# Fusing the expert u and v tables into one gathered row, with a new SBUF layout for the gather and dense phases

A Trainium2 kernel in raw Bass, reviewed for correctness before it was run.

## The reference

~~~python
import jax, jax.numpy as jnp
from jax import lax
import numpy as np
D_MODEL = 1024
BATCH = 1
SEQ = 512
DEPTH = 1
DEC_BATCH = 8
DEC_SEQ = 16
PAST_LEN = 256
CHUNK = 64
Q_BLOCK = 128
EPS = 1e-6
FOX_HEADS = 8
FOX_HEAD_DIM = 64
FOX_WIDTH = FOX_HEADS * FOX_HEAD_DIM
FORGET_BIAS_INIT = 2.0
MLA_HEADS = 8
MLA_NOPE_DIM = 64
MLA_ROPE_DIM = 32
MLA_V_DIM = 64
MLA_Q_LORA = 256
MLA_KV_LORA = 128
MLA_WIDTH = MLA_HEADS * MLA_V_DIM
ROPE_BASE = 10000.0
MIX_WIDTH = FOX_WIDTH + MLA_WIDTH
OFF_FQ = 0
OFF_FK = OFF_FQ + FOX_WIDTH
OFF_FV = OFF_FK + FOX_WIDTH
OFF_FF = OFF_FV + FOX_WIDTH
OFF_CQ = OFF_FF + FOX_HEADS
OFF_CKV = OFF_CQ + MLA_Q_LORA
OFF_KR = OFF_CKV + MLA_KV_LORA
IN_WIDTH = OFF_KR + MLA_ROPE_DIM
PEER_HEADS = 8
PEER_N_KEYS = 128
PEER_EXPERTS = PEER_N_KEYS * PEER_N_KEYS
PEER_KEY_DIM = 256
PEER_HALF = PEER_KEY_DIM // 2
PEER_TOPK = 16
PEER_TOK_BLOCK = 128
kernel_name = "fox_mla_peer_streaming_step"
F32 = jnp.float32
def _rmsnorm(x, g):
    xf = x.astype(F32)
    y = xf * lax.rsqrt(jnp.mean(xf * xf, axis=-1, keepdims=True) + EPS)
    return (y * g.astype(F32)).astype(x.dtype)
def _rope(x, pos):
    half = x.shape[-1] // 2
    inv = ROPE_BASE ** (-jnp.arange(half, dtype=F32) / half)
    ang = pos.astype(F32)[:, None] * inv[None, :]
    shape = (1, pos.shape[0]) + (1,) * (x.ndim - 3) + (half,)
    cos = jnp.cos(ang).reshape(shape)
    sin = jnp.sin(ang).reshape(shape)
    xf = x.astype(F32)
    x1, x2 = xf[..., :half], xf[..., half:]
    return jnp.concatenate([x1 * cos - x2 * sin, x1 * sin + x2 * cos], axis=-1).astype(x.dtype)
def _attend(q, k, v, q_pos, k_pos, c_q, c_k, chunk_causal):
    scale = q.shape[-1] ** -0.5
    s = jnp.einsum('bqhd,bkhd->bhqk', q, k, preferred_element_type=F32) * scale
    if c_q is not None:
        s = s + (jnp.transpose(c_q, (0, 2, 1))[..., :, None]
                 - jnp.transpose(c_k, (0, 2, 1))[..., None, :])
    if chunk_causal:
        mask = (k_pos[None, :] // CHUNK) <= (q_pos[:, None] // CHUNK)
    else:
        mask = k_pos[None, :] <= q_pos[:, None]
    s = jnp.where(mask, s, -jnp.inf)
    p = jax.nn.softmax(s, axis=-1)
    return jnp.einsum('bhqk,bkhd->bqhd', p.astype(v.dtype), v)
def _sweep(q, k, v, pos, c, chunk_causal):
    B, S = q.shape[0], q.shape[1]
    nb = S // Q_BLOCK
    def one(i):
        start = i * Q_BLOCK
        qb = lax.dynamic_slice_in_dim(q, start, Q_BLOCK, 1)
        pb = lax.dynamic_slice_in_dim(pos, start, Q_BLOCK, 0)
        cb = None if c is None else lax.dynamic_slice_in_dim(c, start, Q_BLOCK, 1)
        return _attend(qb, k, v, pb, pos, cb, c, chunk_causal)
    out = lax.map(one, jnp.arange(nb))
    return jnp.moveaxis(out, 0, 1).reshape(B, S, out.shape[-2], out.shape[-1])
def _peer(h, w_pq, sub_keys, peer_u, peer_v):
    T, D = h.shape
    pad = (-T) % PEER_TOK_BLOCK
    blocks = jnp.pad(h, ((0, pad), (0, 0))).reshape(-1, PEER_TOK_BLOCK, D)
    def one(xb):
        q = (xb @ w_pq).reshape(PEER_TOK_BLOCK, PEER_HEADS, PEER_KEY_DIM).astype(F32)
        q = q * lax.rsqrt(jnp.mean(q * q, axis=-1, keepdims=True) + EPS)
        s1 = jnp.einsum('thd,hnd->thn', q[..., :PEER_HALF], sub_keys[0].astype(F32))
        s2 = jnp.einsum('thd,hnd->thn', q[..., PEER_HALF:], sub_keys[1].astype(F32))
        v1, i1 = lax.top_k(s1, PEER_TOPK)
        v2, i2 = lax.top_k(s2, PEER_TOPK)
        cand = (v1[..., :, None] + v2[..., None, :]).reshape(PEER_TOK_BLOCK, PEER_HEADS, PEER_TOPK * PEER_TOPK)
        sv, si = lax.top_k(cand, PEER_TOPK)
        e = (jnp.take_along_axis(i1, si // PEER_TOPK, axis=-1) * PEER_N_KEYS
             + jnp.take_along_axis(i2, si % PEER_TOPK, axis=-1))
        g = jax.nn.softmax(sv, axis=-1).reshape(PEER_TOK_BLOCK, PEER_HEADS * PEER_TOPK)
        e = e.reshape(PEER_TOK_BLOCK, PEER_HEADS * PEER_TOPK)
        a = jnp.einsum('tkd,td->tk', peer_u[e], xb, preferred_element_type=F32)
        act = (jax.nn.gelu(a, approximate=False) * g).astype(peer_v.dtype)
        return jnp.einsum('tk,tkd->td', act, peer_v[e])
    out = lax.map(one, blocks).reshape(-1, D)
    return out[:T]
def _layer(x, pos, past, g_mix, w_in, b_f, g_q, w_uq, g_kv, w_ukv, w_o, g_ffn,
           w_pq, sub_keys, peer_u, peer_v):
    B, S, D = x.shape
    h = _rmsnorm(x, g_mix)
    z = h @ w_in
    fq = z[..., OFF_FQ:OFF_FK].reshape(B, S, FOX_HEADS, FOX_HEAD_DIM)
    fk = z[..., OFF_FK:OFF_FV].reshape(B, S, FOX_HEADS, FOX_HEAD_DIM)
    fv = z[..., OFF_FV:OFF_FF].reshape(B, S, FOX_HEADS, FOX_HEAD_DIM)
    flogf = jax.nn.log_sigmoid(z[..., OFF_FF:OFF_CQ].astype(F32) + b_f.astype(F32))
    cq = _rmsnorm(z[..., OFF_CQ:OFF_CKV], g_q)
    q = (cq @ w_uq).reshape(B, S, MLA_HEADS, MLA_NOPE_DIM + MLA_ROPE_DIM)
    q = jnp.concatenate([q[..., :MLA_NOPE_DIM], _rope(q[..., MLA_NOPE_DIM:], pos)], axis=-1)
    ckv = _rmsnorm(z[..., OFF_CKV:OFF_KR], g_kv)
    krope = _rope(z[..., OFF_KR:IN_WIDTH], pos)
    new_state = (fk, fv, flogf, ckv, krope)
    if past is None:
        fk_all, fv_all, logf_all, ckv_all, kr_all = new_state
        k_pos = pos
    else:
        pk, pv, plf, pckv, pkr = past
        fk_all = jnp.concatenate([pk, fk.astype(pk.dtype)], axis=1)
        fv_all = jnp.concatenate([pv, fv.astype(pv.dtype)], axis=1)
        logf_all = jnp.concatenate([plf.astype(F32), flogf], axis=1)
        ckv_all = jnp.concatenate([pckv, ckv.astype(pckv.dtype)], axis=1)
        kr_all = jnp.concatenate([pkr, krope.astype(pkr.dtype)], axis=1)
        k_pos = jnp.arange(pk.shape[1] + S, dtype=jnp.int32)
    L = fk_all.shape[1]
    c_all = jnp.cumsum(logf_all.astype(F32), axis=1)
    kv = (ckv_all @ w_ukv).reshape(B, L, MLA_HEADS, MLA_NOPE_DIM + MLA_V_DIM)
    mk = jnp.concatenate([kv[..., :MLA_NOPE_DIM],
                          jnp.broadcast_to(kr_all[:, :, None, :], (B, L, MLA_HEADS, MLA_ROPE_DIM)).astype(kv.dtype)],
                         axis=-1)
    mv = kv[..., MLA_NOPE_DIM:]
    if past is None:
        fo = _sweep(fq, fk_all, fv_all, pos, c_all, False)
        mo = _sweep(q, mk, mv, pos, None, True)
    else:
        fo = _attend(fq, fk_all, fv_all, pos, k_pos, c_all[:, L - S:], c_all, False)
        mo = _attend(q, mk, mv, pos, k_pos, None, None, True)
    o = jnp.concatenate([fo.reshape(B, S, FOX_WIDTH), mo.reshape(B, S, MLA_WIDTH).astype(fo.dtype)], axis=-1) @ w_o
    x = x + o
    h2 = _rmsnorm(x, g_ffn)
    x = x + _peer(h2.reshape(B * S, D), w_pq, sub_keys, peer_u, peer_v).reshape(B, S, D)
    return x, new_state
def setup_inputs(seed: int = 0) -> dict:
    key = jax.random.key(seed)
    ks = jax.random.split(key, 24)
    n = jax.random.normal
    D = D_MODEL
    return {
        "x_prompt": n(ks[0], (BATCH, SEQ, D), F32),
        "x_sample": n(ks[1], (DEC_BATCH, DEC_SEQ, D), F32),
        "cache_fox_k": n(ks[2], (DEPTH, DEC_BATCH, PAST_LEN, FOX_HEADS, FOX_HEAD_DIM), F32),
        "cache_fox_v": n(ks[3], (DEPTH, DEC_BATCH, PAST_LEN, FOX_HEADS, FOX_HEAD_DIM), F32),
        "cache_fox_logf": jax.nn.log_sigmoid(FORGET_BIAS_INIT + n(ks[4], (DEPTH, DEC_BATCH, PAST_LEN, FOX_HEADS), F32)),
        "cache_mla_ckv": n(ks[5], (DEPTH, DEC_BATCH, PAST_LEN, MLA_KV_LORA), F32),
        "cache_mla_krope": n(ks[6], (DEPTH, DEC_BATCH, PAST_LEN, MLA_ROPE_DIM), F32),
        "g_mix": 1.0 + 0.02 * n(ks[7], (DEPTH, D), F32),
        "w_in": n(ks[8], (DEPTH, D, IN_WIDTH), F32) * D ** -0.5,
        "b_f": FORGET_BIAS_INIT + 0.1 * n(ks[9], (DEPTH, FOX_HEADS), F32),
        "g_q": 1.0 + 0.02 * n(ks[10], (DEPTH, MLA_Q_LORA), F32),
        "w_uq": n(ks[11], (DEPTH, MLA_Q_LORA, MLA_HEADS * (MLA_NOPE_DIM + MLA_ROPE_DIM)), F32) * MLA_Q_LORA ** -0.5,
        "g_kv": 1.0 + 0.02 * n(ks[12], (DEPTH, MLA_KV_LORA), F32),
        "w_ukv": n(ks[13], (DEPTH, MLA_KV_LORA, MLA_HEADS * (MLA_NOPE_DIM + MLA_V_DIM)), F32) * MLA_KV_LORA ** -0.5,
        "w_o": n(ks[14], (DEPTH, MIX_WIDTH, D), F32) * MIX_WIDTH ** -0.5,
        "g_ffn": 1.0 + 0.02 * n(ks[15], (DEPTH, D), F32),
        "w_pq": n(ks[16], (DEPTH, D, PEER_HEADS * PEER_KEY_DIM), F32) * D ** -0.5,
        "peer_sub_keys": n(ks[17], (DEPTH, 2, PEER_HEADS, PEER_N_KEYS, PEER_HALF), F32) * PEER_HALF ** -0.5,
        "peer_u": n(ks[18], (DEPTH, PEER_EXPERTS, D), F32) * D ** -0.5,
        "peer_v": n(ks[19], (DEPTH, PEER_EXPERTS, D), F32) * PEER_HEADS ** -0.5,
        "g_final": 1.0 + 0.02 * n(ks[20], (D,), F32),
    }
def reference(x_prompt, x_sample, cache_fox_k, cache_fox_v, cache_fox_logf, cache_mla_ckv,
              cache_mla_krope, g_mix, w_in, b_f, g_q, w_uq, g_kv, w_ukv, w_o, g_ffn, w_pq,
              peer_sub_keys, peer_u, peer_v, g_final):
    pos_p = jnp.arange(x_prompt.shape[1], dtype=jnp.int32)
    past_len = cache_fox_k.shape[2]
    pos_s = past_len + jnp.arange(x_sample.shape[1], dtype=jnp.int32)
    yp, ys = x_prompt, x_sample
    st_p, st_s = [], []
    for l in range(DEPTH):
        lw = (g_mix[l], w_in[l], b_f[l], g_q[l], w_uq[l], g_kv[l], w_ukv[l], w_o[l], g_ffn[l],
              w_pq[l], peer_sub_keys[l], peer_u[l], peer_v[l])
        yp, new_p = _layer(yp, pos_p, None, *lw)
        past = (cache_fox_k[l], cache_fox_v[l], cache_fox_logf[l], cache_mla_ckv[l], cache_mla_krope[l])
        ys, new_s = _layer(ys, pos_s, past, *lw)
        st_p.append(new_p)
        st_s.append(new_s)
    y_prompt = _rmsnorm(yp, g_final)
    y_sample = _rmsnorm(ys, g_final)
    p_fox_k = jnp.stack([s[0] for s in st_p])
    p_fox_v = jnp.stack([s[1] for s in st_p])
    p_fox_logf = jnp.stack([s[2] for s in st_p])
    p_mla_ckv = jnp.stack([s[3] for s in st_p])
    p_mla_krope = jnp.stack([s[4] for s in st_p])
    s_fox_k = jnp.stack([s[0] for s in st_s])
    s_fox_v = jnp.stack([s[1] for s in st_s])
    s_fox_logf = jnp.stack([s[2] for s in st_s])
    s_mla_ckv = jnp.stack([s[3] for s in st_s])
    s_mla_krope = jnp.stack([s[4] for s in st_s])
    return (y_prompt, y_sample, p_fox_k, p_fox_v, p_fox_logf, p_mla_ckv, p_mla_krope,
            s_fox_k, s_fox_v, s_fox_logf, s_mla_ckv, s_mla_krope)
_drawn_inputs = setup_inputs
def setup_inputs(seed=0):
    import zlib
    import numpy as np
    out = dict(_drawn_inputs(seed))
    spreads = {}
    factors = {'g_mix': 2.823, 'g_q': 6.605, 'g_kv': 3.053, 'g_final': 8.645, 'g_ffn': 5.769}
    for name, (base, spread) in spreads.items():
        noise = np.random.default_rng([zlib.crc32(name.encode()), seed]).standard_normal(out[name].shape)
        drawn = base * np.exp(spread * noise) if base else spread * noise
        out[name] = __import__('jax').numpy.asarray(drawn.astype(out[name].dtype))
    for name, factor in factors.items():
        out[name] = (out[name] * factor).astype(out[name].dtype)
    return out
~~~

## The kernel before

This version passed the check below.

Parts that the change does not touch are left out, as marked.

~~~python
from contextlib import ExitStack
import numpy as np
import concourse.bass as bass
from concourse import mybir
F32 = mybir.dt.float32
F32R = mybir.dt.float32r
BF16 = mybir.dt.bfloat16
U32 = mybir.dt.uint32
ALU = mybir.AluOpType
ACT = mybir.ActivationFunctionType
AX = mybir.AxisListType
P = 128
D = 1024
KD = D // P
SEQ, DB, DS, PAST = 512, 8, 16, 256
TP = SEQ // P
T = TP + 1
NT = T * P
FH, HD = 8, 64
MH, NOPE, ROPE, VD = 8, 64, 32, 64
QL, KVL = 256, 128
L = PAST + DS
R_FF, R_CQ, R_CKV, R_KR = 0, FH, FH + QL, FH + QL + KVL
RW = R_KR + ROPE
FOX_SCALE = float(HD) ** -0.5
MLA_SCALE = float(NOPE + ROPE) ** -0.5
PH, NK, TK = 8, 128, 16
SEL = PH * TK
HALF = TK // 2
CAND = HALF * TK + HALF
EPS = 1e-6
NEG = -1e30
GROUP = 2
TD = 3
NTD = TD * P
TG = T - TD
BLOCKS = NK
PER = 4
GI = SEL // (PER * GROUP)
assert TG * GI * PER == BLOCKS
CHUNK = 32
CHUNKS = NTD // CHUNK
QUERY_ORDER = [("queries", 0), ("scores", 0), ("queries", 1), ("scores", 1)] + [
    (step, h + n) for h in range(2, PH, 2) for step in ("queries", "scores") for n in range(2)]
PARTS = 4
PART = CHUNK // PARTS
LAST_ORDER = [*range(TD, T), *range(TD)]
def peer_step_kernel(nc, t_in, t_out):
# ... lines 49 to 58 left out
    with ExitStack() as ctx:
        def sem(name):
            return ctx.enter_context(nc.semaphore(name))
# ... lines 62 to 152 left out
        h2_at = l1.at
        h2 = l1("h2", [P, T, D])
        gfin = l1("gfin", [P, D])
        gate = l1("gate", [P, T, SEL])
        eidx = l1("eidx", [P, TG * SEL], U32)
        iota = l1("iota", [P, NK])
        gsum = l1("gsum", [P, 2, T * PH])
        ix = l1("ix", [P, PER, GROUP], U32)
        e_at = l1.at
        e1 = l1("e1", [P, T, SEL])
        e2 = l1("e2", [P, T, SEL])
        gap = l1("gap", [P, T, SEL])
        g_at = l1.at
        gffn = l1("gffn", [P, D])
        h2T = l1("h2T", [P, KD, NT])
        wpq = l1("wpq", [P, 2, KD, 2 * P])
        assert l1.at <= a_at
        l2 = Region(a_at)
        w_o = l2("w_o", [P, 8, D])
        assert l2.at <= a_at + 4 * MH * (NT + SEQ)
        top_at = end - 2 * 4 * KD * NTD
        hd = Region(top_at)
        hh = hd("hh", [P, KD, NTD], F32R)
        hl = hd("hl", [P, KD, NTD], F32R)
        l3 = Region(a_at)
        pq = l3("pq", [P, 2, 2, NT])
        pq2 = l3("pq2", [P, 2, 2, NT])
        keysT = l3("keysT", [P, 2 * PH, NK])
        scb = l3("scb", [P, 2, T, 2, NK])
        rt = l3("rt", [P, 2, 8])
        rs = l3("rs", [P, 2, 8])
        sr = l3("sr", [P, 2, T, 2, NK])
        cand_at = l3.at
        cand = l3("cand", [P, 2, T, CAND])
        candr = l3("candr", [P, 2, T, CAND])
        onehot = l3("onehot", [P, 2, T, TK, TK])
        onehot2 = Region(cand_at)("onehot2", [P, 2, T, TK, TK])
        assert TK * TK <= 2 * CAND
        v16 = l3("v16", [P, 2, T, 2, TK])
        i16 = l3("i16", [P, 2, T, 2, TK], U32)
# ... lines 193 to 197 left out
        outer = l3("outer", [P, 2, T, TK], U32)
        assert l3.at <= top_at
        k9 = Region(g_at)
        i1T = k9("i1T", [P, NTD])
        i2T = k9("i2T", [P, NTD])
        gT = k9("gT", [P, NTD])
        bsel = k9("bsel", [P, PARTS, PART, NK])
        asel = k9("asel", [P, PARTS, PART, NK])
        stage = k9("stage", [P, 2, NK, CHUNK])
        assert k9.at <= top_at
        gbuf = Region(h2_at)("gbuf", [P, 2, CHUNKS, PER, CHUNK])
        assert TD * D >= 2 * PER * NTD
        z0 = Region(e_at)
        dots = z0("dots", [P, PER, GROUP])
        gelu = z0("gelu", [P, PER, GROUP])
        wts = z0("wts", [P, PER, GROUP])
        zero = z0("zero", [P, 512], F32R)
        actv = z0("actv", [P, 2, NTD])
        assert z0.at <= g_at
        k10 = Region(g_at)
        vbuf = k10("vbuf", [P, PER, GROUP, D])
        v_at = k10.at
        vb = k10("vb", [P, PER, D])
        vl = Region(v_at)("vl", [P, PER, D], F32R)
        vh = k10("vh", [P, 2, D], F32R)
        ga = k10("ga", [P, 2, NTD])
        acth = k10("acth", [P, 2, NTD], F32R)
        actl = k10("actl", [P, 2, NTD], F32R)
        k10 = Region(max(k9.at, k10.at))
        u_at = k10.at
        ub = k10("ub", [P, PER, KD, P])
        ul = Region(u_at)("ul", [P, PER, KD, P], F32R)
        uh = k10("uh", [P, 2, KD, P], F32R)
        ubuf = k10("ubuf", [P, PER, GROUP, D])
        assert k10.at <= top_at
        k11 = Region(g_at)
        yout = k11("yout", [P, T, D])
        spill = nc.dram_tensor("gate_matrix", [CHUNKS, P, NK, CHUNK], F32, kind="Internal").ap()
        ps = ctx.enter_context(nc.psum_tensor("ps", [P, 8, 512], F32))
        x_loaded, first_loaded = [sem("x_loaded0"), sem("x_loaded1")], sem("first_loaded")
        c_loaded, wr_loaded, wk_loaded, wv_loaded, wq_loaded, wu_loaded = (
            sem(n) for n in ("c_loaded", "wr_loaded", "wk_loaded", "wv_loaded", "wq_loaded", "wu_loaded"))
        squares, meansq, rms_ready, h_ready = (sem(n) for n in ("squares", "meansq", "rms_ready", "h_ready"))
        h_hi_ready, h_split, w_hi_ready, w_split = (
            sem(n) for n in ("h_hi_ready", "h_split", "w_hi_ready", "w_split"))
        proj_done, proj_copied = sem("proj_done"), sem("proj_copied")
        ss_ready, rt_ready, ff_abs, ff_log, rows_ready = (
# ... lines 245 to 266 left out
        asel_ones, asel_ready, bsel_ready = sem("asel_ones"), sem("asel_ready"), sem("bsel_ready")
        sel_used, g_copied, g_stored = sem("sel_used"), sem("g_copied"), sem("g_stored")
        stage_free, bank_free, dense_open = sem("stage_free"), sem("bank_free"), sem("dense_open")
        ub_loaded = [sem(f"ub_loaded{k}") for k in range(PER)]
        vb_loaded = [sem(f"vb_loaded{k}") for k in range(PER)]
        gb_loaded = sem("gb_loaded")
        uh_ready, vh_ready, ul_ready, vl_ready = sem("uh_ready"), sem("vh_ready"), sem("ul_ready"), sem("vl_ready")
        a_done, ga_ready, act_ready, acth_ready, actl_ready, av_done = (
            sem(n) for n in ("a_done", "ga_ready", "act_ready", "acth_ready", "actl_ready", "av_done"))
        g_used, dense_done = sem("g_used"), sem("dense_done")
        ix_ready, eidx_ready = sem("ix_ready"), sem("eidx_ready")
        onehot_ready, decoded, decode_chain = sem("onehot_ready"), sem("decoded"), sem("decode_chain")
        u_loaded = [sem(f"u_loaded{k}") for k in range(PER)]
        v_loaded = [sem(f"v_loaded{k}") for k in range(PER)]
        dots_done, gelu_done, acc_done, y_link = sem("dots_done"), sem("gelu_done"), sem("acc_done"), sem("y_link")
        sum_ready = sem("sum_ready")
        ss3_ready, rt4_ready, y_ready, y_stored = (
            sem(n) for n in ("ss3_ready", "rt4_ready", "y_ready", "y_stored"))
        act_chain, dve_chain, dve_loop, pool_chain = (
            sem(n) for n in ("act_chain", "dve_chain", "dve_loop", "pool_chain"))
        wait_carrier = sem("wait_carrier")
        UNITS, SAMPLES = 64, 2 * DB
        plan = []
        for m in range(UNITS):
            plan.append(("prompt", m))
            plan += [("sample", k) for k in range(SAMPLES) if 8 + 7 * k // 2 == m + 1]
        ALL = len(plan)
        assert ALL == UNITS + SAMPLES
        place = {unit_: n for n, unit_ in enumerate(plan)}
        def is_prompt(n):
# ... lines 297 to 310 left out
        def _(sp):
# ... lines 312 to 314 left out
            for n in range(2):
                k = slice(n * KD // 2, (n + 1) * KD // 2)
                ld(hT[:, k], t_in["xT"][:, k]).then_inc(x_loaded[n], 16)
            ld(wr[:], t_in["wr"]).then_inc(wr_loaded, 16)
            for dst, name in ((ident, "ident"), (c_rope, "c_rope"), (c_rrow, "c_rrow"),
                              (cb, "cb"), (bfb, "bfb"), (gq, "gq"), (gkv, "gkv")):
                ld(dst[:], t_in[name]).then_inc(c_loaded, 16)
            ld(selh[0:96], t_in["selh"]).then_inc(c_loaded, 16)
            ld(selb[0:DB * FH], t_in["selb"]).then_inc(c_loaded, 16)
            ld(wk[:], t_in["wk"]).then_inc(wk_loaded, 16)
            for dst, name in ((w_uq, "w_uq"), (w_uk, "w_uk"), (w_uv, "w_uv")):
                ld(dst[:], t_in[name]).then_inc(wu_loaded, 16)
            ld(w_ukT[0:NOPE], t_in["w_ukT"]).then_inc(wu_loaded, 16)
            sp.wait_ge(meansq, 1)
# ... lines 329 to 343 left out
            for b in range(DB):
                ld(lfs[b * FH:(b + 1) * FH, PAST:L], new_logf[b], allow_slow_non_contiguous=True).then_inc(lfs_loaded, 16)
            def load_batch(b):
                s = b % 2
# ... lines 348 to 352 left out
                q = batch_loaded[s]
                new = slice(SEQ + b * DS, SEQ + (b + 1) * DS)
                ld(kTs[:, s, :, 0:PAST], t_in["past_k"][b]).then_inc(q, 16)
                ld(vs[:, s], t_in["past_v"][b].rearrange("(j p) c -> p j c", p=P)).then_inc(q, 16)
# ... lines 357 to 362 left out
            for b in range(DB):
                if b >= 2 and batch_read(b - 3 if b > 2 else 0) <= mla_read < batch_read(b - 2):
                    sp.wait_ge(pv_done, mla_read)
                    ld(w_o[:], t_in["w_o"]).then_inc(wo_loaded, 16)
# ... lines 367 to 369 left out
            sp.wait_ge(lat_copied, 1)
            ld(x2[:], t_in["xr"].rearrange("(t p) c -> p t c", p=P)).then_inc(late_loaded, 16)
            ld(gffn[:], t_in["gffn"]).then_inc(late_loaded, 16)
            ld(gfin[:], t_in["gfin"]).then_inc(late_loaded, 16)
            ld(iota[:], t_in["iota"]).then_inc(late_loaded, 16)
            for h in range(PH):
                if h >= 2:
                    sp.wait_ge(pq_done, h - 1)
                ld(wpq[:, h % 2], t_in["wpq"][h]).then_inc(wpq_loaded[h % 2], 16)
                if h == 1:
                    sp.wait_ge(out_done, T)
                    ld(keysT[:], t_in["keysT"]).then_inc(late_loaded, 16)
            def load_u(block, slot):
                ld(ub[:, slot].rearrange("p k e -> p (k e)"),
                   t_in["peer_uT"][block].rearrange("a p k -> p (a k)")).then_inc(ub_loaded[slot], 16)
            sp.wait_ge(eidx_ready, 1)
            load_u(slice(0, 1), 0)
            sp.sem_inc(stage_free, 2)
            with sp.Fori(0, CHUNKS) as c:
                sp.wait_ge(g_copied, (c + 1) * CHUNK // 4)
                ld(spill[bass.ds(c, 1)].rearrange("a p k t -> p (a k t)"),
                   stage[:, bass.ds(c % 2, 1)].rearrange("p a k t -> p (a k t)")).then_inc(g_stored, 16)
                sp.wait_ge(g_stored, 16 * c + 16)
                sp.sem_inc(stage_free, 1)
            sp.wait_ge(g_stored, 16 * CHUNKS)
            sp.wait_ge(sel_used, NTD + CHUNK)
            with sp.Fori(0, TG) as t:
                with sp.Fori(0, GI) as j:
                    i = t * GI + j
                    sp.wait_ge(g_used, i + 1)
                    for q in range(4):
                        cs = slice(q * CHUNKS // 4, (q + 1) * CHUNKS // 4)
                        ld(gbuf[:, bass.ds(i % 2, 1), cs].rearrange("p a c k t -> p (a c) (k t)"),
                           spill[cs, :, bass.ds(i * PER, PER), :].rearrange("c p k t -> p c (k t)")).then_inc(gb_loaded, 16)
                    for s in range(PER):
                        n = i * PER + s
                        sp.wait_ge(a_done, n + 1)
                        load_u(bass.ds((n + 1) % BLOCKS, 1), (s + 1) % PER)
                        sp.wait_ge(av_done, n + 1)
                        ld(vb[:, s], t_in["peer_v"][bass.ds(n * P, P), :]).then_inc(vb_loaded[s], 16)
            sp.wait_ge(ub_loaded[0], 16 * (BLOCKS // PER + 1))
            for u, t in enumerate(LAST_ORDER):
                sp.wait_ge(y_ready, u + 1)
                ld(t_out["y"][t * P:(t + 1) * P], yout[:, t]).then_inc(y_stored, 16)
            sp.wait_ge(y_stored, 16 * T)
        @block.gpsimd
        def _(pool):
            links = [0]
            def link(ins):
                links[0] += 1
                ins.then_inc(pool_chain, 1)
                pool.wait_ge(pool_chain, links[0])
# ... lines 422 to 429 left out
            for c in range(4):
                for hh in range(2):
                    rows = slice(64 * hh, 64 * hh + 64)
                    nc.gpsimd.tensor_copy(qbd[rows, c, :, 2 * c + hh, :],
                                          fqT[rows, c, SEQ:NT].rearrange("p (b q) -> p b q", b=DB)).then_inc(qbd_ready, 1)
                    pool.wait_ge(qbd_ready, 2 * c + hh + 1)
            for b in range(DB):
                s = b % 2
                new = slice(b * DS, (b + 1) * DS)
                if b == 0:
                    pool.wait_ge(state_stored, 16 * 5)
                    pool.wait_ge(qs_ready, 3)
                    pool.wait_ge(mk_copied, 8)
                    pool.wait_ge(tr_copied, 10)
                if b >= 2:
                    pool.wait_ge(pv_done, batch_read(b - 2))
                for i, (dst, src) in enumerate(((kTs[:, s, :, PAST:L], kT[:, :, SEQ + b * DS:SEQ + (b + 1) * DS]),
                                                (ckTs[:, s, PAST:L], zT[:, TP, 2, new]),
                                                (krTs[64:96, s, PAST:L], zT[64:96, TP, 3, new]))):
                    nc.gpsimd.tensor_copy(dst, src).then_inc(new_keys, 1)
                    pool.wait_ge(new_keys, 3 * b + i + 1)
            def gather(dst, table, slot, e, done):
                nc.gpsimd.indirect_dma_start(
                    out=dst[:, slot, e, :], out_offset=None, in_=t_in[table],
                    in_offset=bass.IndirectOffsetOnAxis(ix[:, slot, e:e + 1], 0),
                    bounds_check=NK * NK - 1, oob_is_err=True).then_inc(done[slot], 16)
            DECODE_LINKS = 8
            def decode(pair, parts):
                done = [0]
                def decode_step(ins):
                    done[0] += 1
                    ins.then_inc(decode_chain, 1)
                    pool.wait_ge(decode_chain, pair * DECODE_LINKS + done[0])
                    pool.sem_inc(wait_carrier, 1)
                for c, oh, dst in parts:
                    pool.wait_ge(onehot_ready, pair * 2 + (1 if c else 2))
                    pool.sem_inc(wait_carrier, 1)
                    x = both(oh)
# ... lines 468 to 471 left out
                    for s in range(2):
                        ins = nc.gpsimd.tensor_tensor(dst[:, :, bass.ds((pair * 2 + s) * TK, TK)],
                                                      oh[:, s, :, :, 0], oh[:, s, :, :, 1], ALU.add)
                    ins.then_inc(decoded, 1)
            with pool.Fori(0, PH // 2 - 1) as pair:
                decode(pair, ((1, onehot2, e2), (0, onehot, e1)))
            decode(PH // 2 - 1, ((1, onehot2, e2),))
            pool.wait_ge(eidx_ready, 1)
            for s in range(PER):
                nc.gpsimd.tensor_copy(ix[:, s], eidx[:, s * GROUP:(s + 1) * GROUP]).then_inc(ix_ready, 1)
            pool.wait_ge(ix_ready, PER)
            for s in range(PER):
                for e in range(GROUP):
                    gather(ubuf, "peer_u", s, e, u_loaded)
            pool.wait_ge(selT_copied, 3)
            with pool.Fori(0, CHUNKS) as c:
                for q in range(PARTS):
                    pool.wait_ge(asel_ones, PARTS * c + q + 1)
                    pool.sem_inc(wait_carrier, 1)
                    nc.gpsimd.tensor_tensor(
                        asel[:, q], asel[:, q],
                        gT[:, bass.ds(c * CHUNK + q * PART, PART)].unsqueeze(2).broadcast_to([P, PART, NK]),
                        ALU.mult).then_inc(asel_ready, 1)
            pool.wait_ge(g_stored, 16 * CHUNKS)
            pool.wait_ge(sel_used, NTD + CHUNK)
            for s in range(PER):
                for e in range(GROUP):
                    gather(vbuf, "peer_v", s, e, v_loaded)
            with pool.Fori(1, TG * GI) as i:
                for s in range(PER):
                    n = i * PER + s
                    pool.wait_ge(acc_done, n + 1)
                    pool.sem_inc(wait_carrier, 1)
                    nc.gpsimd.tensor_copy(ix[:, s], eidx[:, bass.ds(n * GROUP, GROUP)]).then_inc(ix_ready, 1)
                    pool.wait_ge(ix_ready, n + 1)
                    pool.sem_inc(wait_carrier, 1)
                    for e in range(GROUP):
                        gather(ubuf, "peer_u", s, e, u_loaded)
                    for e in range(GROUP):
                        gather(vbuf, "peer_v", s, e, v_loaded)
        @block.scalar
        def _(act):
            links = [0]
            A = nc.scalar.activation
            def link(ins):
                links[0] += 1
                ins.then_inc(act_chain, 1)
                act.wait_ge(act_chain, links[0])
            for k in range(KD):
                if k % (KD // 2) == 0:
                    act.wait_ge(x_loaded[k // (KD // 2)], 16)
                A(sq[:, k], hT[:, k], ACT.Square).then_inc(squares, 1)
# ... lines 524 to 645 left out
            for u, dst in enumerate((gT, i1T, i2T)):
                act.wait_ge(selT_done, u + 1)
                A(dst[:], ps[:, u, 0:NTD], ACT.Copy).then_inc(selT_copied, 1)
            act.wait_ge(selT_copied, 3)
            act.sem_inc(bank_free, CHUNK // 4)
# ... lines 651 to 662 left out
            with act.Fori(0, TG) as t:
                with act.Fori(0, GI) as j:
                    i = t * GI + j
                    for s in range(PER):
                        n, nxt = i * PER + s, (s + 1) % PER
                        act.wait_ge(vb_loaded[s], 16 * i + 16)
                        act.wait_ge(av_done, n + 3)
                        A(vh[:, s % 2], vb[:, s], ACT.Copy).then_inc(vh_ready, 1)
                        act.wait_ge(ub_loaded[nxt], 16 * i + (32 if nxt == 0 else 16))
                        act.wait_ge(a_done, n + 3)
# ... lines 673 to 689 left out
        def _(pe):
# ... lines 691 to 753 left out
            for u in range(12):
                if u >= 4:
                    pe.wait_ge(mk_copied, u - 3)
                if u < 8:
                    mm(ps[0:NOPE, u % 4], w_uk[:, u], zT[:, 0:TP, 2, :], start=True, stop=True).then_inc(mk_done, 1)
                else:
                    mm(ps[:, u % 4], zT[:, u - 8, 2, :], w_uv[:], start=True, stop=True).then_inc(mk_done, 1)
            for h in range(MH):
                last = mm(ps[:, 4 + h // 4, (h % 4) * P:(h % 4 + 1) * P], w_ukT[0:NOPE, h], qmT[0:NOPE, h, SEQ:NT],
# ... lines 763 to 765 left out
            def scores(n):
# ... lines 767 to 774 left out
                if is_prompt(n):
# ... lines 776 to 778 left out
                    if kind == 0:
                        rows = slice(64 * hh, 64 * hh + 64)
                        mm(bank[:, 0:nk], fqT[rows, c, i * P:(i + 1) * P], kT[rows, c, 0:nk], start=True, stop=False)
                        mm(bank[:, 0:nk], selh[0:96, h], nc3[0:96, 0:nk], start=False, stop=False)
                        mm(diag, identb, fmask, start=False, stop=True).then_inc(s_done, 1)
                    else:
                        mm(bank[:, 0:nk], qmT[0:96, h, i * P:(i + 1) * P], kmT[0:96, h, 0:nk], start=True, stop=False)
                        mm(diag, identb, mmask, start=False, stop=True).then_inc(s_done, 1)
                    return
                b, kind = divmod(plan[n][1], 2)
                s = b % 2
                if kind == 0:
# ... lines 791 to 798 left out
                    mm(bank[:, 0:L], selb[0:64, b], ncS[0:64], start=False, stop=False)
                    mm(bank[:, PAST:L], identb, nmask, start=False, stop=True).then_inc(s_done, 1)
                else:
                    mm(bank[:, 0:L], qps[:, b].rearrange("p h q -> p (h q)"), ckTs[:, s], start=True, stop=False)
                    mm(bank[:, 0:L], qrs[64:96, b].rearrange("p h q -> p (h q)"), krTs[64:96, s],
                       start=False, stop=True).then_inc(s_done, 1)
            def transpose_probabilities(n):
                pe.wait_ge(p_ready, n + 1)
# ... lines 807 to 927 left out
            for u, src in enumerate((gate, e1, e2)):
                if u == 1:
                    pe.wait_ge(eidx_ready, 1)
                for t in range(TD):
                    last = tr(ps[:, u, t * P:(t + 1) * P], src[:, t], ident[:])
# ... lines 933 to 949 left out
            for b in range(2 * TD):
                mm(ps[:, b], zero[:, 0:P], zero[:], start=True, stop=False, skip_group_check=True)
            def values_block(s, done, last_block=False):
                for d in range(TD):
                    for n, (a, v) in enumerate(((acth[:, s % 2], vh[:, s % 2]), (acth[:, s % 2], vl[:, s]),
# ... lines 955 to 958 left out
                    if last_block or d == TD - 1:
                        ins.then_inc(done, 1)
            pe.sem_inc(a_done, 3)
            pe.sem_inc(av_done, 3)
# ... lines 963 to 981 left out
        def _(dve):
            V = nc.vector
            links = [0]
            def link(ins):
                links[0] += 1
                ins.then_inc(dve_chain, 1)
                dve.wait_ge(dve_chain, links[0])
            def low_part(low, full, high, high_ready, count, done):
                dve.wait_ge(high_ready, count)
                V.tensor_tensor(low, full, high.bitcast(F32), ALU.subtract).then_inc(done, 1)
            V.memset(krl[:], 0.0)
            V.memset(nc3[:], 0.0)
# ... lines 994 to 1066 left out
            def row_max(n):
                dve.wait_ge(s_done, n + 1)
                V.tensor_reduce(small[:, 32 + n % 4:33 + n % 4], ps[:, n % 3, 0:keys_of(n)], AX.X, ALU.max,
                                negate=True).then_inc(max_ready, 1)
            def normalise(n):
                dve.wait_ge(exp_done, n + 1)
                q = small[:, 36 + n % 4:37 + n % 4]
                link(V.reciprocal(q, q))
                pr = prob[:, n % 4, 0:keys_of(n)]
                V.tensor_scalar(pr, pr, q, None, ALU.mult).then_inc(p_ready, 1)
            def copy_out(n):
                dve.wait_ge(pv_done, n + 1)
# ... lines 1079 to 1118 left out
            LINKS = 18
            dve.sem_inc(decoded, 2)
            def head_pair(pair):
                q = [0]
                def step(ins):
# ... lines 1124 to 1126 left out
                    dve.sem_inc(wait_carrier, 1)
                def top16(src, rest, val, idx, read=None):
                    for a, v in zip(src, val):
                        ins = V.max(v[:, 0:8], a)
# ... lines 1131 to 1168 left out
                V.tensor_scalar(hi[:], ci[:], 4, None, ALU.logical_shift_right)
                step(V.tensor_scalar(lo[:], ci[:], TK - 1, None, ALU.bitwise_and))
                step(V.scalar_tensor_tensor(out=outer[:], in0=ci[:], scalar=float(HALF * TK), in1=lo[:],
                                            op0=ALU.is_ge, op1=ALU.mult))
# ... lines 1173 to 1185 left out
                dve.sem_inc(wait_carrier, 1)
                assert q[0] == LINKS, q[0]
            with dve.Fori(0, PH // 2 - 1) as pair:
                head_pair(pair)
# ... lines 1190 to 1202 left out
            dve.wait_ge(decoded, 2 + PH - 1)
            V.scalar_tensor_tensor(out=eidx[:].rearrange("p (t k) -> p t k", t=TG), in0=e1[:, TD:T], scalar=float(NK),
                                   in1=e2[:, TD:T], op0=ALU.mult, op1=ALU.add).then_inc(eidx_ready, 1)
            dve.wait_ge(selT_copied, 3)
            part = [P, PART, NK]
            keys = iota[:].unsqueeze(1).broadcast_to(part)
            with dve.Fori(0, CHUNKS) as c:
                for q in range(PARTS):
                    cols = lambda x: x[:, bass.ds(c * CHUNK + q * PART, PART)].unsqueeze(2).broadcast_to(part)
                    dve.wait_ge(sel_used, c * CHUNK + q * PART + PART)
                    V.tensor_tensor(asel[:, q], keys, cols(i1T), ALU.is_equal).then_inc(asel_ones, 1)
# ... lines 1214 to 1216 left out
            dve.wait_ge(g_stored, 16 * CHUNKS)
            for zeros in (zero[:], acth[:, 1], actl[:, 1], vh[:, 1], vl[:, PER - 1]):
                V.memset(zeros.bitcast(F32), 0.0).then_inc(dense_open, 1)
            dve.wait_ge(dense_open, 5)
            for first, count in ((actl_ready, 1), (vl_ready, 1), (g_used, 2), (ga_ready, 2), (acc_done, PER)):
                dve.sem_inc(first, count)
            XL = PER * GROUP
            with dve.Fori(0, TG) as t:
                row = lambda x: x[:, bass.ds(t + TD, 1), :].rearrange("p a k -> p (a k)")
                with dve.Fori(0, GI) as j:
                    i = t * GI + j
                    q = [0]
                    def chained(ins):
                        q[0] += 1
                        ins.then_inc(y_link, 1)
                        dve.wait_ge(y_link, i * XL + q[0])
                    for s in range(PER):
                        n, slot, nxt = i * PER + s, s % 2, (s + 1) % PER
                        dve.wait_ge(u_loaded[s], 16 * GROUP * i + 16 * GROUP)
                        for e in range(GROUP):
                            ins = V.scalar_tensor_tensor(out=ubuf[:, s, e], in0=ubuf[:, s, e], scalar=1.0, in1=row(h2),
                                                         op0=ALU.mult, op1=ALU.mult, accum_out=dots[:, s, e:e + 1])
                        ins.then_inc(dots_done, 1)
                        low_part(vl[:, s], vb[:, s], vh[:, slot], vh_ready, n + 1, vl_ready)
                        low_part(ul[:, nxt], ub[:, nxt], uh[:, nxt % 2], uh_ready, n + 2, ul_ready)
                        if s == 0:
                            dve.wait_ge(gb_loaded, 64 * i + 64)
                        dve.wait_ge(ga_ready, n + 3)
                        V.tensor_tensor(actv[:, slot].rearrange("p (c t) -> p c t", c=CHUNKS),
                                        ga[:, slot].rearrange("p (c t) -> p c t", c=CHUNKS),
                                        gbuf[:, bass.ds(i % 2, 1), :, s, :].rearrange("p a c t -> p (a c) t"), ALU.mult).then_inc(act_ready, 1)
                        dve.wait_ge(gelu_done, n + 1)
                        chained(V.tensor_tensor(wts[:, s], gelu[:, s],
                                                gate[:].rearrange("p t k -> p (t k)")[:, bass.ds(TD * SEL + n * GROUP, GROUP)],
                                                ALU.mult))
                        low_part(actl[:, slot], actv[:, slot], acth[:, slot], acth_ready, n + 1, actl_ready)
                        if s == PER - 1:
                            dve.wait_ge(actl_ready, n + 2)
                            dve.sem_inc(g_used, 1)
                        dve.wait_ge(v_loaded[s], 16 * GROUP * i + 16 * GROUP)
                        for e in range(GROUP):
                            ins = V.scalar_tensor_tensor(out=row(x2), in0=vbuf[:, s, e], scalar=wts[:, s, e:e + 1],
                                                         in1=row(x2), op0=ALU.mult, op1=ALU.add)
                            if e < GROUP - 1:
                                chained(ins)
                        ins.then_inc(acc_done, 1)
                        dve.wait_ge(acc_done, n + 1 + PER)
                    assert q[0] == XL
            def scale_rows(t):
                link(V.reciprocal(small[:, 50 + t:51 + t], small[:, 45 + t:46 + t]))
                V.scalar_tensor_tensor(out=yout[:, t], in0=x2[:, t], scalar=small[:, 50 + t:51 + t], in1=gfin[:],
                                       op0=ALU.mult, op1=ALU.mult).then_inc(y_ready, 1)
            for t in LAST_ORDER[:TG]:
                V.scalar_tensor_tensor(out=yout[:, t], in0=x2[:, t], scalar=1.0, in1=x2[:, t], op0=ALU.mult, op1=ALU.mult,
                                       accum_out=small[:, 40 + t:41 + t]).then_inc(ss3_ready, 1)
            for u, t in enumerate(LAST_ORDER[:TG]):
                dve.wait_ge(rt4_ready, u + 1)
                scale_rows(t)
            for t in range(TD):
                dve.wait_ge(dense_done, t + 1)
                V.tensor_tensor(x2[:, t], x2[:, t], ps[:, 2 * t:2 * t + 2].rearrange("p a b -> p (a b)"), ALU.add).then_inc(sum_ready, 1)
            dve.wait_ge(sum_ready, TD)
            dve.wait_ge(rt4_ready, TG + 1)
            for t in range(TD):
                scale_rows(t)
def _rope_tables():
    half = ROPE // 2
    inv = (np.float32(10000.0) ** (-np.arange(half, dtype=np.float32) / np.float32(half))).astype(np.float32)
    pos = np.concatenate([np.arange(SEQ), np.tile(PAST + np.arange(DS), DB)]).astype(np.float32)
    ang = pos[:, None] * inv[None, :]
    return np.cos(ang).astype(np.float32), np.sin(ang).astype(np.float32)
def _constants():
    cos, sin = _rope_tables()
    j = np.arange(P) % 32
    sign = np.where(j < 16, -1.0, 1.0).astype(np.float32)[:, None]
    c_rope = np.stack([cos.T[j % 16], sin.T[j % 16] * sign], 1) * np.float32(MLA_SCALE)
    c_rrow = np.stack([cos, sin]).reshape(2, T, P, 16).transpose(2, 0, 1, 3)
    selh = np.zeros((3, 32, FH, P), mybir.dt.np(BF16))
    selh[:, np.arange(FH), np.arange(FH)] = 1
    selb = np.zeros((DB, FH, DB, FH, DS), np.float32)
    for b in range(DB):
        for h in range(FH):
            selb[b, h, b, h] = 1
    q, k = np.arange(P)[:, None], np.arange(P)[None]
    fmask = np.where(k <= q, 0, NEG)
    mmask = np.where(k // 64 <= q // 64, 0, NEG)
    nmask = np.where(np.arange(DS)[None] <= q % DS, 0, NEG)
    cb = np.concatenate([np.eye(P), fmask, mmask, nmask], 1).astype(mybir.dt.np(BF16))
    return {"ident": np.eye(P, dtype=np.float32), "ones": np.ones((P, P), np.float32), "c_rope": c_rope.astype(np.float32),
            "c_rrow": c_rrow, "iota": np.broadcast_to(np.arange(NK, dtype=np.float32), (P, NK)), "selh": selh.reshape(96, FH, P), "selb": selb.reshape(DB * FH, DB, P), "cb": cb}
def _arrays(i):
    f = lambda x: np.asarray(x)
    fold = lambda w: w.reshape(KD, P, -1).transpose(1, 0, 2)
    x = np.concatenate([f(i["x_prompt"]).reshape(SEQ, D), f(i["x_sample"]).reshape(DB * DS, D)])
    w_in = f(i["w_in"])[0]
    fw = FH * HD
# ... lines 1313 to 1316 left out
    keys = f(i["peer_sub_keys"])[0]
    tile = lambda v: np.broadcast_to(v, (P,) + v.shape)
    return {
        **_constants(),
        "xT": fold(x.T), "xr": x,
        "gm": f(i["g_mix"])[0].reshape(KD, P).T,
        "wr": fold(w_in[:, 3 * fw:]), "wk": fold(w_in[:, fw:2 * fw]), "wv": fold(w_in[:, 2 * fw:3 * fw]), "wq": fold(w_in[:, :fw]),
        "bfb": tile(np.broadcast_to(f(i["b_f"])[0], (T, FH))),
        "gq": tile(f(i["g_q"])[0]), "gkv": tile(f(i["g_kv"])[0]),
        "w_uq": np.concatenate([w_uq, r2, r1], -1),
        "w_uk": w_ukv[..., :NOPE], "w_uv": w_ukv[..., NOPE:].reshape(KVL, MH * VD),
        "w_ukT": w_ukv[..., :NOPE].transpose(2, 1, 0),
        "past_k": ck.transpose(0, 3, 2, 1), "past_v": f(i["cache_fox_v"])[0].reshape(DB, PAST, fw),
        "past_logf": f(i["cache_fox_logf"])[0].transpose(0, 2, 1).reshape(DB * FH, PAST),
        "past_ckv": f(i["cache_mla_ckv"])[0], "past_ckvT": f(i["cache_mla_ckv"])[0].transpose(0, 2, 1),
        "past_krT": f(i["cache_mla_krope"])[0].transpose(0, 2, 1),
        "w_o": f(i["w_o"])[0].reshape(8, P, D).transpose(1, 0, 2),
        "gffn": tile(f(i["g_ffn"])[0]), "gfin": tile(f(i["g_final"])),
        "wpq": f(i["w_pq"])[0].reshape(KD, P, PH, 2 * P).transpose(2, 1, 0, 3),
        "keysT": keys.transpose(3, 1, 0, 2).reshape(P, 2 * PH, NK),
        "peer_uT": f(i["peer_u"])[0].reshape(BLOCKS, P, KD, P).transpose(0, 3, 2, 1).reshape(BLOCKS, P, D),
        "peer_u": f(i["peer_u"])[0], "peer_v": f(i["peer_v"])[0],
    }
_OUTS = {"y": (NT, D), "fk": (NT, FH * HD), "fv": (NT, FH * HD), "logf": (NT, FH), "ckv": (NT, KVL), "krope": (NT, ROPE)}
def kernel(**inputs):
    import concourse.bacc as _bacc
    from concourse.bass_utils import run_bass_kernel_spmd as _run
    nc = _bacc.Bacc("TRN2", target_bir_lowering=False, num_devices=1)
    arrays, t_in, t_out = {}, {}, {}
    for name, a in _arrays(inputs).items():
        a = np.ascontiguousarray(a)
        arrays[f"in_{name}"] = a
        t_in[name] = nc.dram_tensor(f"in_{name}", a.shape, mybir.dt.from_np(a.dtype), kind="ExternalInput").ap()
    for name, shape in _OUTS.items():
        t_out[name] = nc.dram_tensor(f"out_{name}", shape, F32, kind="ExternalOutput").ap()
# ... lines 1352 to 1360 left out
~~~

## The change

The two expert tables are joined column-wise into `peer_uv`, so one indirect DMA brings both the u row and the v row of a selected expert. This halves the number of gathers and merges `u_loaded` and `v_loaded` into `uv_loaded`. The combined buffer `uvbuf` sits just under `top_at`, so all of its entries but one can be fetched while the gate matrix is being built. The dense-phase buffers move down to `g_at`, and the first `load_u` is delayed until the gate-matrix buffers beneath it are free.

~~~diff
--- before.py
+++ after.py
@@ -214,23 +214,21 @@
         zero = z0("zero", [P, 512], F32R)
         actv = z0("actv", [P, 2, NTD])
         assert z0.at <= g_at
         k10 = Region(g_at)
-        vbuf = k10("vbuf", [P, PER, GROUP, D])
-        v_at = k10.at
         vb = k10("vb", [P, PER, D])
-        vl = Region(v_at)("vl", [P, PER, D], F32R)
+        vl = Region(g_at)("vl", [P, PER, D], F32R)
         vh = k10("vh", [P, 2, D], F32R)
         ga = k10("ga", [P, 2, NTD])
         acth = k10("acth", [P, 2, NTD], F32R)
         actl = k10("actl", [P, 2, NTD], F32R)
-        k10 = Region(max(k9.at, k10.at))
         u_at = k10.at
         ub = k10("ub", [P, PER, KD, P])
         ul = Region(u_at)("ul", [P, PER, KD, P], F32R)
         uh = k10("uh", [P, 2, KD, P], F32R)
-        ubuf = k10("ubuf", [P, PER, GROUP, D])
-        assert k10.at <= top_at
+        uv_at = top_at - 4 * PER * GROUP * 2 * D
+        assert k10.at <= uv_at and k9.at <= uv_at + 4 * 2 * D
+        uvbuf = Region(uv_at)("uvbuf", [P, PER, GROUP, 2, D])
         k11 = Region(g_at)
         yout = k11("yout", [P, T, D])
         spill = nc.dram_tensor("gate_matrix", [CHUNKS, P, NK, CHUNK], F32, kind="Internal").ap()
         ps = ctx.enter_context(nc.psum_tensor("ps", [P, 8, 512], F32))
@@ -275,10 +273,9 @@
             sem(n) for n in ("a_done", "ga_ready", "act_ready", "acth_ready", "actl_ready", "av_done"))
         g_used, dense_done = sem("g_used"), sem("dense_done")
         ix_ready, eidx_ready = sem("ix_ready"), sem("eidx_ready")
         onehot_ready, decoded, decode_chain = sem("onehot_ready"), sem("decoded"), sem("decode_chain")
-        u_loaded = [sem(f"u_loaded{k}") for k in range(PER)]
-        v_loaded = [sem(f"v_loaded{k}") for k in range(PER)]
+        uv_loaded = [sem(f"uv_loaded{k}") for k in range(PER)]
         dots_done, gelu_done, acc_done, y_link = sem("dots_done"), sem("gelu_done"), sem("acc_done"), sem("y_link")
         sum_ready = sem("sum_ready")
         ss3_ready, rt4_ready, y_ready, y_stored = (
             sem(n) for n in ("ss3_ready", "rt4_ready", "y_ready", "y_stored"))
@@ -381,10 +378,8 @@
                     ld(keysT[:], t_in["keysT"]).then_inc(late_loaded, 16)
             def load_u(block, slot):
                 ld(ub[:, slot].rearrange("p k e -> p (k e)"),
                    t_in["peer_uT"][block].rearrange("a p k -> p (a k)")).then_inc(ub_loaded[slot], 16)
-            sp.wait_ge(eidx_ready, 1)
-            load_u(slice(0, 1), 0)
             sp.sem_inc(stage_free, 2)
             with sp.Fori(0, CHUNKS) as c:
                 sp.wait_ge(g_copied, (c + 1) * CHUNK // 4)
                 ld(spill[bass.ds(c, 1)].rearrange("a p k t -> p (a k t)"),
@@ -392,8 +387,9 @@
                 sp.wait_ge(g_stored, 16 * c + 16)
                 sp.sem_inc(stage_free, 1)
             sp.wait_ge(g_stored, 16 * CHUNKS)
             sp.wait_ge(sel_used, NTD + CHUNK)
+            load_u(slice(0, 1), 0)
             with sp.Fori(0, TG) as t:
                 with sp.Fori(0, GI) as j:
                     i = t * GI + j
                     sp.wait_ge(g_used, i + 1)
@@ -405,9 +401,9 @@
                         n = i * PER + s
                         sp.wait_ge(a_done, n + 1)
                         load_u(bass.ds((n + 1) % BLOCKS, 1), (s + 1) % PER)
                         sp.wait_ge(av_done, n + 1)
-                        ld(vb[:, s], t_in["peer_v"][bass.ds(n * P, P), :]).then_inc(vb_loaded[s], 16)
+                        ld(vb[:, s], t_in["peer_uv"][bass.ds(n * P, P), D:2 * D]).then_inc(vb_loaded[s], 16)
             sp.wait_ge(ub_loaded[0], 16 * (BLOCKS // PER + 1))
             for u, t in enumerate(LAST_ORDER):
                 sp.wait_ge(y_ready, u + 1)
                 ld(t_out["y"][t * P:(t + 1) * P], yout[:, t]).then_inc(y_stored, 16)
@@ -447,13 +443,13 @@
                                                 (ckTs[:, s, PAST:L], zT[:, TP, 2, new]),
                                                 (krTs[64:96, s, PAST:L], zT[64:96, TP, 3, new]))):
                     nc.gpsimd.tensor_copy(dst, src).then_inc(new_keys, 1)
                     pool.wait_ge(new_keys, 3 * b + i + 1)
-            def gather(dst, table, slot, e, done):
+            def gather(slot, e):
                 nc.gpsimd.indirect_dma_start(
-                    out=dst[:, slot, e, :], out_offset=None, in_=t_in[table],
+                    out=uvbuf[:, slot, e].rearrange("p a d -> p (a d)"), out_offset=None, in_=t_in["peer_uv"],
                     in_offset=bass.IndirectOffsetOnAxis(ix[:, slot, e:e + 1], 0),
-                    bounds_check=NK * NK - 1, oob_is_err=True).then_inc(done[slot], 16)
+                    bounds_check=NK * NK - 1, oob_is_err=True).then_inc(uv_loaded[slot], 16)
             DECODE_LINKS = 8
             def decode(pair, parts):
                 done = [0]
                 def decode_step(ins):
@@ -481,9 +477,10 @@
                 nc.gpsimd.tensor_copy(ix[:, s], eidx[:, s * GROUP:(s + 1) * GROUP]).then_inc(ix_ready, 1)
             pool.wait_ge(ix_ready, PER)
             for s in range(PER):
                 for e in range(GROUP):
-                    gather(ubuf, "peer_u", s, e, u_loaded)
+                    if (s, e) != (0, 0):
+                        gather(s, e)
             pool.wait_ge(selT_copied, 3)
             with pool.Fori(0, CHUNKS) as c:
                 for q in range(PARTS):
                     pool.wait_ge(asel_ones, PARTS * c + q + 1)
@@ -493,11 +490,9 @@
                         gT[:, bass.ds(c * CHUNK + q * PART, PART)].unsqueeze(2).broadcast_to([P, PART, NK]),
                         ALU.mult).then_inc(asel_ready, 1)
             pool.wait_ge(g_stored, 16 * CHUNKS)
             pool.wait_ge(sel_used, NTD + CHUNK)
-            for s in range(PER):
-                for e in range(GROUP):
-                    gather(vbuf, "peer_v", s, e, v_loaded)
+            gather(0, 0)
             with pool.Fori(1, TG * GI) as i:
                 for s in range(PER):
                     n = i * PER + s
                     pool.wait_ge(acc_done, n + 1)
@@ -505,11 +500,9 @@
                     nc.gpsimd.tensor_copy(ix[:, s], eidx[:, bass.ds(n * GROUP, GROUP)]).then_inc(ix_ready, 1)
                     pool.wait_ge(ix_ready, n + 1)
                     pool.sem_inc(wait_carrier, 1)
                     for e in range(GROUP):
-                        gather(ubuf, "peer_u", s, e, u_loaded)
-                    for e in range(GROUP):
-                        gather(vbuf, "peer_v", s, e, v_loaded)
+                        gather(s, e)
         @block.scalar
         def _(act):
             links = [0]
             A = nc.scalar.activation
@@ -1231,11 +1224,11 @@
                         ins.then_inc(y_link, 1)
                         dve.wait_ge(y_link, i * XL + q[0])
                     for s in range(PER):
                         n, slot, nxt = i * PER + s, s % 2, (s + 1) % PER
-                        dve.wait_ge(u_loaded[s], 16 * GROUP * i + 16 * GROUP)
+                        dve.wait_ge(uv_loaded[s], 16 * GROUP * i + 16 * GROUP)
                         for e in range(GROUP):
-                            ins = V.scalar_tensor_tensor(out=ubuf[:, s, e], in0=ubuf[:, s, e], scalar=1.0, in1=row(h2),
+                            ins = V.scalar_tensor_tensor(out=uvbuf[:, s, e, 0], in0=uvbuf[:, s, e, 0], scalar=1.0, in1=row(h2),
                                                          op0=ALU.mult, op1=ALU.mult, accum_out=dots[:, s, e:e + 1])
                         ins.then_inc(dots_done, 1)
                         low_part(vl[:, s], vb[:, s], vh[:, slot], vh_ready, n + 1, vl_ready)
                         low_part(ul[:, nxt], ub[:, nxt], uh[:, nxt % 2], uh_ready, n + 2, ul_ready)
@@ -1252,11 +1245,10 @@
                         low_part(actl[:, slot], actv[:, slot], acth[:, slot], acth_ready, n + 1, actl_ready)
                         if s == PER - 1:
                             dve.wait_ge(actl_ready, n + 2)
                             dve.sem_inc(g_used, 1)
-                        dve.wait_ge(v_loaded[s], 16 * GROUP * i + 16 * GROUP)
                         for e in range(GROUP):
-                            ins = V.scalar_tensor_tensor(out=row(x2), in0=vbuf[:, s, e], scalar=wts[:, s, e:e + 1],
+                            ins = V.scalar_tensor_tensor(out=row(x2), in0=uvbuf[:, s, e, 1], scalar=wts[:, s, e:e + 1],
                                                          in1=row(x2), op0=ALU.mult, op1=ALU.add)
                             if e < GROUP - 1:
                                 chained(ins)
                         ins.then_inc(acc_done, 1)
@@ -1334,9 +1326,9 @@
         "gffn": tile(f(i["g_ffn"])[0]), "gfin": tile(f(i["g_final"])),
         "wpq": f(i["w_pq"])[0].reshape(KD, P, PH, 2 * P).transpose(2, 1, 0, 3),
         "keysT": keys.transpose(3, 1, 0, 2).reshape(P, 2 * PH, NK),
         "peer_uT": f(i["peer_u"])[0].reshape(BLOCKS, P, KD, P).transpose(0, 3, 2, 1).reshape(BLOCKS, P, D),
-        "peer_u": f(i["peer_u"])[0], "peer_v": f(i["peer_v"])[0],
+        "peer_uv": np.concatenate([f(i["peer_u"])[0], f(i["peer_v"])[0]], 1),
     }
 _OUTS = {"y": (NT, D), "fk": (NT, FH * HD), "fv": (NT, FH * HD), "logf": (NT, FH), "ckv": (NT, KVL), "krope": (NT, ROPE)}
 def kernel(**inputs):
     import concourse.bacc as _bacc
~~~

## The check

The check is the build for the chip, then a run in the instruction-level simulator with its race detector on. The run must end, and the outputs must be finite and agree with the reference within bounds. The ways it can end:

A. it passes
B. a data race: two accesses to the same memory (SBUF, PSUM or DRAM) that nothing orders, a PSUM bank conflict among them
C. a semaphore race: a wait that different increments can meet, or an increment or clear that is not ordered with a wait and can change what the wait sees
D. deadlock or hang: instructions wait on each other for ever, whether the build finds the cycle, the simulator stops, or the run times out
E. NaN or inf turns up in an output or on the way
F. wrong values: finite, but they differ from the reference by more than the check allows
G. a read of memory that was never written or still holds another tile's data, or an access out of bounds
H. the build refuses the kernel: no space, an operand or instruction that the hardware rules do not allow, or a check of the builder such as low-precision accumulation
I. the chip stops the program with an error

## The review, before the run

Offsets below are bytes per partition from `g_at`.

**Layout.** `k9` holds `i1T`/`i2T`/`gT` at 0–4608, `bsel` to 20992, `asel` to 37376 and `stage` to 70144. The new `k10` holds `vb`/`vl` at 0–16384, `vh` to 24576, `ga` to 27648, `acth` to 30720, `actl` to 33792, `ub`/`ul` to 50176 and `uh` to 58368. `uvbuf` takes 65536 bytes. The old assert gave `top_at` >= 127488, so `uv_at` >= 61952, and both new asserts hold.

**Early gathers.** All entries except (0,0) start at `uv_at + 8192` >= 70144, clear of `k9`. They cover more of `l3` than before, `scb` and most of `sr` among it. Pool issues them after `eidx_ready`, which follows all the DVE routing work and `dve.wait_ge(decoded, 2 + PH - 1)`. PE and ACT work on `l3` lies upstream of that. Entry (0,0) overlaps the end of `stage` and waits for `g_stored` and `sel_used`. Safe.

**`uv_loaded`.** Each slot gets two gathers of 16 per trip, and DVE waits for `32*i + 32`. Slot 0 still gets both on trip 0. A refill waits for `acc_done >= n + 1`; with the initial 4, that means unit n-4 has finished with both halves. Dropping the `v_loaded` wait is sound.

**`load_u` of block 0.** `ub` now overlaps `asel` and `stage`. SP waits for `g_stored` and `sel_used` first. This deadlocks only if ACT takes its first `uh` copy before its chunk loop. Those lines are not shown; after the loop is the likelier place.

**Opening memsets.** `vl[:, PER - 1]`, `vh[:, 1]`, `acth[:, 1]` and `actl[:, 1]` used to lie in `stage` and now lie in `bsel`/`asel`. DVE waits for `g_stored`. The chain from the last PE matmul through ACT's copy, `g_copied`, SP and the DMA should still order them. This is acceptable.

**`peer_uv` shapes.** A gathered row is 2048 floats into `[P, 2048]`. `vb` reads columns `D:2 * D`. Index arithmetic and values are unchanged.

**`yout`: least trust.** `yout = k11("yout", [P, T, D])` still starts at `g_at`, with 4096 bytes per row: row 3 is 12288–16384 and row 4 is 16384–20480. Under the old layout those bytes were `vbuf` slots 1 and 2, which only gathers wrote and only DVE read, so DVE could reuse them freely after its loop. Now row 3 is exactly `vl[:, 3]` and row 4 is exactly `vh[:, 0]`. PE reads both as matmul operands.

The end of the loop decides it. Block 127 has s = 3, so its value product reads `vl[:, 3]`, `vh[:, 1]`, `acth[:, 1]` and `actl[:, 1]`. PE can complete it only after DVE's last `low_part(actl[:, slot], ...)`. The zeroed slot 3 and slot 1 show that PE runs values one block behind, so this product comes after PE's loop and signals `dense_done`. It is 3 token tiles × 3 operand pairs × 2 halves of 512 columns, about 18 matmuls.

Meanwhile DVE does two 1024-element accumulations and leaves the loop. It then runs, for t = 3 and 4, `V.scalar_tensor_tensor(out=yout[:, t], in0=x2[:, t], ...)`. Nothing between them waits on PE: the last wait is on DVE's own `acc_done`. `dve.wait_ge(dense_done, t + 1)` comes only after both squares and both `scale_rows` calls. DVE's write of `yout[:, 3]` is therefore unordered with PE's reads of `vl[:, 3]`. Row 4 against block 126's `vh[:, 0]` has no direct wait either. The Trainium skill's architecture page says engines run independently unless a semaphore joins them, and none does here. The products for token tiles 1 and 2 could also consume squares of `x2` in place of the low part of v.

`scale_rows` writes rows 0–2 of `yout` after all `dense_done` waits, and those writes are safe.

**Chances:** A 5%, B 81%, C 2%, D 7%, E 1%, F 2%, G 1%, H 1%, I 0%.

Forecast: B

## The result

The version read memory that it had not written, or went out of bounds.

~~~text
RuntimeError: Attempt to read data for sbuf tensor vl_165 (id: 122) accessed memory that's potentially conflicting with
  - yout_174 (line 55, 
~~~

## The repair

A later version passed the same check. Against the failing version:

~~~diff
--- before.py
+++ after.py
@@ -222,19 +222,19 @@
         acth = k10("acth", [P, 2, NTD], F32R)
         actl = k10("actl", [P, 2, NTD], F32R)
         u_at = k10.at
         ub = k10("ub", [P, PER, KD, P])
         ul = Region(u_at)("ul", [P, PER, KD, P], F32R)
         uh = k10("uh", [P, 2, KD, P], F32R)
         uv_at = top_at - 4 * PER * GROUP * 2 * D
         assert k10.at <= uv_at and k9.at <= uv_at + 4 * 2 * D
         uvbuf = Region(uv_at)("uvbuf", [P, PER, GROUP, 2, D])
-        k11 = Region(g_at)
+        k11 = Region(uv_at)
         yout = k11("yout", [P, T, D])
         spill = nc.dram_tensor("gate_matrix", [CHUNKS, P, NK, CHUNK], F32, kind="Internal").ap()
         ps = ctx.enter_context(nc.psum_tensor("ps", [P, 8, 512], F32))
         x_loaded, first_loaded = [sem("x_loaded0"), sem("x_loaded1")], sem("first_loaded")
         c_loaded, wr_loaded, wk_loaded, wv_loaded, wq_loaded, wu_loaded = (
             sem(n) for n in ("c_loaded", "wr_loaded", "wk_loaded", "wv_loaded", "wq_loaded", "wu_loaded"))
         squares, meansq, rms_ready, h_ready = (sem(n) for n in ("squares", "meansq", "rms_ready", "h_ready"))
         h_hi_ready, h_split, w_hi_ready, w_split = (
             sem(n) for n in ("h_hi_ready", "h_split", "w_hi_ready", "w_split"))
~~~

## Why

**Fault.** The change moved the dense buffers down to `g_at`: `vl = Region(g_at)("vl", [P, PER, D], F32R)`, with `vh = k10("vh", [P, 2, D], F32R)` after `vb`. The unchanged lines `k11 = Region(g_at)` and `yout = k11("yout", [P, T, D])` still put the output there.

A row of 1024 floats is 4096 bytes per partition. From `g_at`, `vl` fills 0–16384 and `vh` 16384–24576, while the five rows of `yout` fill 0–20480. Rows 0 to 3 of `yout` are therefore the four slots of `vl`, and row 4 is `vh[:, 0]`.

Before the change `g_at` began with `vbuf`, 32768 bytes long. Gathers wrote it and DVE read it, after waiting on `v_loaded`. DVE could therefore reuse it as soon as its own loop ended. The new owners of those bytes include two operands of PE, `vl` and `vh`.

**Order of events.** `LAST_ORDER` is 3, 4, 0, 1, 2. The loop has TG × GI = 2 × 16 = 32 trips of four units, so the last unit is n = 127, with s = 3. There DVE writes `vl[:, 3]` and `actl[:, 1]`, which PE needs for that block.

DVE then finishes its two accumulations and waits for `dve.wait_ge(acc_done, n + 1 + PER)`. That is 132, which the opening 4 and DVE's own 128 increments supply. Nothing there comes from PE.

DVE next runs `V.scalar_tensor_tensor(out=yout[:, t]` with t = 3, over `vl[:, 3]`. Its first wait on PE's last products, `dve.wait_ge(dense_done, t + 1)`, stands after the squares and after the first two `scale_rows`.

`values_block` uses `vl[:, s]` as a matmul operand, and no other reader of `vl` is visible. The message names a read of `vl` conflicting with `yout`. This fits PE reading slot 3 after DVE has taken the bytes for `yout`.

In the lines shown, rows 0 to 2 of `yout` are written by `scale_rows`, after all the `dense_done` waits.

**Repair.** One line, `k11 = Region(uv_at)`, puts `yout` at the start of `uvbuf`. A slot of `uvbuf` is 16384 bytes, so `yout` covers slot 0 and the first 4096 bytes of slot 1. In the dense loop, as far as it is shown, only gathers and DVE touch those bytes.

DVE's last wait per slot is 32 × 31 + 32 = 1024 on `uv_loaded[s]`. That equals 32 trips × 2 gathers × 16, so every gather has landed. DVE's last reads are closed by the `acc_done` wait at 132.

The assert `k10.at <= uv_at` keeps `vl`, `vh` and `ub` below. The 20480 bytes end before `top_at`, since `uvbuf` is 65536 long. This cures the fault: the output no longer shares bytes with an operand of PE's dense products, and the version passed.

The joined table, the single gather, `uv_loaded`, the early gathers and the later `load_u` were left alone, so none of them caused the failure.

**Not settled.** The message is cut off and names no engine, slot or trip. PE's closing lines are left out; that its last product runs after its loop is inferred from the zeroed slot 3 and slot 1 buffers. Whether row 4 would also have met a live read of `vh[:, 0]` is not run. Nor is the other fix, leaving `yout` in place and waiting for all three increments of `dense_done` before the first write to it.

## On a chip

It could do harm on a chip: if DVE writes row 3 first, the matmuls that still have to read `vl[:, 3]` take squares or scaled outputs of `x2` for the low part of v, and rows of `y` among the first 384 prompt tokens, the ones the dense products feed, come out wrong with no error. If PE happens to read first, nothing goes wrong. This rests on the code and on the Trainium skill's architecture page, which says engines are ordered only by semaphores; no chip run is shown.

## The review in hindsight

The review named the cause and the very pair of tensors, but chose B where the result is G. The deciding step was asking who owned the bytes under `yout` before and after the move: "Now row 3 is exactly `vl[:, 3]`". It then looked for a wait on PE between the loop and the first write and found none before `dense_done`.

The letter went wrong on how the fault would be reported. The review wrote that the products "could also consume squares of `x2` in place of the low part of v". That is a read through `vl` of bytes that `yout` has already overwritten. The simulator refused a read of bytes that had passed to another tensor, and that refusal is what ended the run. The review gave G 1% and did not ask which check such a read would meet first. The two names over one address range, and a DVE path to the write that does not wait on PE's last products, pointed to that refusal as well as to a race.

## What to carry to other kernels

When buffers move, recheck every other region that shares any of the old or new bytes, even on lines the change does not touch. Ask which engines and DMAs still read or write the new owner, and find the wait on each of them before the first write through the other name. A reuse that was safe because one engine did all the reading can stop being safe when the bytes become a matmul operand. Two names over live bytes may be reported as a conflicting read and not as a race.
